# A change to a kernel

A Trainium2 kernel in raw Bass. Each change is traced through the code before it is run; then its result is given, and at the end why.

## The inputs

From the reference program:

~~~python
D_MODEL = 2048
BATCH = 1
SEQ = 256
DEPTH = 1
DEC_BATCH = 1
DEC_SEQ = 32
PAST_LEN = 128
CHUNK = 64
N_META = 16
D_RNN = 2560
N_RNN_BLOCKS = 16
RNN_BLOCK = D_RNN // N_RNN_BLOCKS
CONV_W = 4
LRU_C = 8.0
N_HEADS_M = 8
DV_M = D_MODEL // N_HEADS_M
DQK_M = DV_M // 2
HQK = N_HEADS_M * DQK_M
HV = N_HEADS_M * DV_M
N_GROUPS = 4
EXPERTS_PER_GROUP = 4
N_EXPERTS = N_GROUPS * EXPERTS_PER_GROUP
TOP_K_IN_GROUP = 2
D_EXPERT = 512
IN_SIZES = (D_RNN, D_RNN, HQK, HQK, HV, HV, 2 * N_HEADS_M, D_MODEL, D_MODEL)
N_IN = 2 * D_RNN + 2 * HQK + 2 * HV + 2 * N_HEADS_M + 2 * D_MODEL
EPS = 1e-6
kernel_name = "hawk_mlstm_hmoe_streaming_step"
F32 = jnp.float32
~~~

The reference program's inputs, by name, type and shape:

~~~text
x_prompt: float32 [1, 256, 2048]
x_sample: float32 [1, 32, 2048]
state_rglru_conv: float32 [1, 1, 3, 2560]
state_rglru_h: float32 [1, 1, 2560]
state_mlstm_C: float32 [1, 1, 8, 128, 256]
state_mlstm_n: float32 [1, 1, 8, 128]
state_mlstm_m: float32 [1, 1, 8]
meta_tokens: float32 [16, 2048]
norm1_w: float32 [1, 2048]
w_in: float32 [1, 2048, 15376]
b_gates: float32 [1, 16]
conv_w: float32 [1, 4, 2560]
conv_b: float32 [1, 2560]
rg_a_w: float32 [1, 16, 160, 160]
rg_a_b: float32 [1, 2560]
rg_x_w: float32 [1, 16, 160, 160]
rg_x_b: float32 [1, 2560]
rg_lambda: float32 [1, 2560]
mlstm_norm_w: float32 [1, 2048]
w_proj_rnn: float32 [1, 2560, 2048]
w_proj_mlstm: float32 [1, 2048, 2048]
w_out: float32 [1, 2048, 2048]
norm2_w: float32 [1, 2048]
w_router_group: float32 [1, 2048, 4]
b_router_group: float32 [1, 4]
w_router_expert: float32 [1, 2048, 16]
b_router_expert: float32 [1, 16]
w_exp_gate: float32 [1, 16, 2048, 512]
w_exp_up: float32 [1, 16, 2048, 512]
w_exp_down: float32 [1, 16, 512, 2048]
norm_f_w: float32 [2048]
~~~

## The kernel

This version passes the check below. Parts that the changes do not touch are left out, as marked.

~~~python
def build(nc, A, O):
    import concourse.bass as bass
    from concourse import mybir
    from contextlib import ExitStack
    F32, I32, F32R = mybir.dt.float32, mybir.dt.int32, mybir.dt.float32r
    ACT, ALU, AX = mybir.ActivationFunctionType, mybir.AluOpType, mybir.AxisListType
    P = 128
    NM, DM = A["meta_tokens"].shape
    NP, NS = A["x_prompt"].shape[1], A["x_sample"].shape[1]
    TP = NM + NP
    T = TP + NS
    DR = A["conv_w"].shape[2]
    CW = A["conv_w"].shape[1]
    NB, RB = A["rg_a_w"].shape[1], A["rg_a_w"].shape[2]
    NH, DQK, DV = A["state_mlstm_C"].shape[2:]
# ... lines 16 to 22 left out
    TT = [(0, P), (P, P), (2 * P, T - 2 * P)]
    NL = TT[2][1]
    PL = TP - 2 * P
    G = 4
    GT = KR // G
    BG = NB // G
    PADDED = T + 2 * (CW - 1)
    CONV = PADDED - (CW - 1)
    S0 = TP + CW - 1
# ... lines 32 to 37 left out
    CAP = P // 2
    NPAIR = NE // 2
    MAXR = -(-T // CAP)
    ROUND_ROWS = NE * CAP
    SLOTS = MAXR * ROUND_ROWS
    w_in = A["w_in"][0].rearrange("(k p) n -> p k n", p=P)
    w_pr = A["w_proj_rnn"][0].rearrange("(k p) n -> p k n", p=P)
    w_pm = A["w_proj_mlstm"][0].rearrange("(k p) n -> p k n", p=P)
    w_out = A["w_out"][0].rearrange("(k p) n -> p k n", p=P)
    w_eg = A["w_exp_gate"][0].rearrange("e (p k) n -> p e k n", p=P)
# ... lines 48 to 53 stand in the diff
    with ctx:
        place = {}
        def sb(name, shape, dt=F32):
            place[name] = (nc.sbuf_base + 31) // 32 * 32
# ... lines 58 to 60 left out
        def sem(name):
            return ctx.enter_context(nc.semaphore(name))
        def bcast(row):
            return row.partition_broadcast(P)
# ... lines 65 to 68 left out
        BW = 2 * T + 3 * DV
        HB = sb("HB", [P, NH, BW])
        XG = sb("XG", [P, 2 * KR, PADDED])
        ident = sb("ident", [P, P])
        ones = sb("ones", [P, P])
        before = sb("before", [P, P])
        tri = sb("tri", [P, TP])
        trl = sb("trl", [NL, NL])
# ... lines 77 to 80 left out
        AB = sb("AB", [P, GT, CONV])
# ... lines 82 to 84 left out
        hb16 = sb("hb16", [P, 2 * NH])
# ... lines 86 to 88 left out
        HBf = HB[:, :, :].rearrange("p a b -> p (a b)")
# ... lines 90 to 98 left out
        RT = [HB[:, GT + j // 2, HV0 + (j % 2) * 3 * P:HV0 + (j % 2) * 3 * P + CONV] for j in range(GT)]
        tmp = HB[:, NH - 1, HV0 + 3 * P:HV0 + 3 * P + CONV]
# ... lines 101 to 105 left out
        negM, expnm = ml(T), ml(T)
        rows0 = at[0]
        og_s = ml(2 * T)
        DW = T + TP - P - NS + NL
        dw, hh, sq = ml(DW), ml(2 * T), ml(2 * T)
        rd, es, kp, ks = ml(T), ml(T), ml(3 * DQK), ml(DQK)
        selM, selE = ml(T), ml(T)
# ... lines 113 to 117 left out
        small2 = sb("small2", [P, NS])
# ... lines 119 to 121 left out
        sidx = sb("sidx", [CAP, 2, 2], I32)
        sidx_f = sidx[:, :, :].bitcast(F32)
        nrounds = sb("nrounds", [P, 2], I32)
        slot_i = sb("slot_i", [P, 2, 3], I32)
        gidx = sb("gidx", [P, 2], I32)
# ... lines 127 to 129 left out
        bank = [ctx.enter_context(nc.psum_tensor(f"bank{i}", [P, 512], F32)) for i in range(8)]
# ... lines 131 to 134 left out
        SC = [(P, 0, TP, 0), (P, TP, TP - P, P), (NL, TP + TP - P, NL, 2 * P)]
        slot_full = [sem(f"slot_full{b}") for b in range(4)]
        groups_done, dve_evac, act_evac = sem("groups_done"), sem("dve_evac"), sem("act_evac")
        dve_steps, act_steps = sem("dve_steps"), sem("act_steps")
        n0b = sq[:, 0:P]
        diag8 = sb("diag8", [NH, 2 * NH])[:, :]
# ... lines 141 to 146 stand in the diff
        ysb = HBf[:, 3 * DM:5 * DM].rearrange("p (e n) -> p e n", e=2)
        def half(slot, c):
            return slot[:, c * HW:(c + 1) * HW].rearrange("p (k n) -> p k n", k=KE)
        HW = UW // 2
# ... lines 151 to 155 left out
        HC = KE * CAP
# ... lines 157 to 161 left out
        add2 = tri[:, 0:CAP]
        x_high = rounded("x_high", "XNT", 0, KD * T).rearrange("p (k t) -> p k t", k=KD)
        x_low = rounded("x_low", "OG", 0, KD * T).rearrange("p (k t) -> p k t", k=KD)
        hb_rounded = rounded("hb_rounded", "HB", 0, NH * BW).rearrange("p (h n) -> p h n", h=NH)
# ... lines 166 to 175 left out
        wg_high, wg_low = (rounded(f"wg_high{c}", "AB", c * KD * 40, KD * 40).rearrange("p (k n) -> p k n", k=KD) for c in range(2))
        y1 = xntok
        nbf = OGf[:, DM:2 * DM]
        nb2 = [HB[:, 1 + j, 0:4 * P] for j in range(KD // 4)]
# ... lines 180 to 215 left out
        HEAD0 = [60, 66, 72, 78, 84, 90, 94, 98, 102]
# ... lines 217 to 247 left out
        rounds_ready = sem("rounds_ready")
# ... lines 249 to 256 left out
        gate_evac = sem("gate_evac")
        par_loaded = sem("par_loaded")
        gif_done = sem("gif_done")
        rows_t = sem("rows_t")
        gt_mm = sem("gt_mm")
# ... lines 262 to 268 stand in the diff
        h_ready = sem("h_ready")
        sq_h = sem("sq_h")
        pe_ss = sem("pe_ss")
        kp_ready = sem("kp_ready")
# ... lines 273 to 291 left out
        rows_gathered = sem("rows_gathered")
        rows_t_done = sem("rows_t_done")
# ... lines 294 to 319 left out
        y_out = sem("y_out")
        y_free = sem("y_free")
# ... lines 322 to 337 left out
        row_exp = sem("row_exp")
        og_ready = sem("og_ready")
        d_ready = sem("d_ready")
        wi_ready = sem("wi_ready")
# ... lines 342 to 355 left out
        fin_std = sem("fin_std")
        cn_ready = sem("cn_ready")
        vec_ready = sem("vec_ready")
        xr_loaded = sem("xr_loaded")
        xf_loaded = [sem(f"xf_loaded{i}") for i in range(3)]
        x2_stored = sem("x2_stored")
        tokw_ready = sem("tokw_ready")
        sidx_loaded = sem("sidx_loaded")
        adds_begun = sem("adds_begun")
        fin_out = sem("fin_out")
        zeroed = sem("zeroed")
        out_stored = sem("out_stored")
        rows_out = sem("rows_out")
        xn2_stored = sem("xn2_stored")
        perm_written = sem("perm_written")
        idx_loaded = sem("idx_loaded")
        y_stored = sem("y_stored")
        pool_steps = sem("pool_steps")
        def wait_apart(eng, reached, counter, value):
            value = eng.to_reg(value)
            eng.wait_ge(reached, 1)
            eng.wait_ge(counter, value)
# ... lines 378 to 380 left out
            def step(self, ins, beside=None):
                ins.then_inc(self.counter, 1)
                self.n += 1
                if beside is None:
                    self.eng.wait_ge(self.counter, self.base + self.n)
                else:
                    wait_apart(self.eng, beside, self.counter, self.base + self.n)
# ... lines 388 to 395 left out
        def _(sp):
# ... lines 397 to 399 left out
            for name, k in (("norm1_w", KD), ("norm2_w", KD), ("mlstm_norm_w", KD), ("conv_b", KR),
                            ("rg_a_b", KR), ("rg_x_b", KR), ("rg_lambda", KR)):
                sp.dma_start(vstage[r:r + k, 0, :], rows_of(name, k)).then_inc(vec_loaded, 16)
                r += k
            sp.dma_start(vstage[0:CW * KR, 1, :], A["conv_w"][0].rearrange("w (k f) -> (w k) f", k=KR)).then_inc(vec_loaded, 16)
            sp.dma_start(vstage[CW * KR:VB_ROWS, 1, :], A["state_rglru_h"][0].rearrange("a (k f) -> (a k) f", k=KR)).then_inc(vec_loaded, 16)
            sp.dma_start(vstage[0:VC_ROWS - NH, 2, :], A["state_rglru_conv"][0, 0].rearrange("w (k f) -> (w k) f", k=KR)).then_inc(vec_loaded, 16)
            sp.dma_start(vstage[VC_ROWS - NH:VC_ROWS, 2, :], A["state_mlstm_n"][0, 0]).then_inc(vec_loaded, 16)
            def load_params():
                sp.dma_start(wgif[:, :, :], w_in[:, :, C_GIF:C_GIF + 2 * NH]).then_inc(par_loaded, 16)
                sp.dma_start(gates8[:, 2:4], A["b_gates"][0].rearrange("(c h) -> h c", h=NH), allow_slow_non_contiguous=True).then_inc(par_loaded, 16)
                sp.dma_start(gates8[:, 0:1], A["state_mlstm_m"][0].rearrange("a h -> h a"), allow_slow_non_contiguous=True).then_inc(par_loaded, 16)
# ... lines 412 to 421 left out
                    c = C_MG + DM + (n - N_MG) * P
                    return w_in[:, :, c:c + P]
                w, c = (w_pm, n - N_PM) if n < N_OUT else (w_out, n - N_OUT)
                return w[:, :, c * P:(c + 1) * P]
# ... lines 426 to 431 stand in the diff
                short = N_PR <= n < N_MG and (n - N_PR) % 5 == 4
                sp.dma_start(dst.rearrange("p (k n) -> p k n", k=KR - KD if short else KD), chunk(n)).then_inc(slot_full[n % 4], 16)
                if n == 3:
                    load_params()
                if n == KR:
                    sp.dma_start(wrt[:, :, 0:NG], A["w_router_group"][0].rearrange("(k p) n -> p k n", p=P)).then_inc(wrt_loaded, 16)
                    sp.dma_start(wrt[:, :, NG:NG + NE], A["w_router_expert"][0].rearrange("(k p) n -> p k n", p=P)).then_inc(wrt_loaded, 16)
# ... lines 439 to 445 left out
            for b in (0, 2, 1, 3):
                sp.wait_ge(groups_done, G_MOE - 2 if b % 2 == 0 else G_MOE)
                if b == 2:
                    sp.wait_ge(t_split, G_MOE - 1)
                sp.dma_start(unit_view(b, b), expert_unit(slice(0, 1), b)).then_inc(slot_full[b], 16)
            sp.wait_ge(x2_t, KD)
            sp.dma_start(nbf, bcast(A["norm_f_w"])).then_inc(nbf_loaded, 16)
            sp.wait_ge(x2_ready, KD)
            for i, (t, n) in enumerate(TT):
                sp.dma_start(x_rows[t:t + n, :], xtok[0:n, i, :]).then_inc(x2_stored, 16)
            sp.wait_ge(rounds_ready, 1)
            n = sp.value_load(nrounds[0:1, 1:2], min_val=1, max_val=MAXR)
            tail = sp.value_load(nrounds[0:1, 0:1], min_val=NPAIR - 1, max_val=MAXR * NPAIR - 1)
            def unit(t, j, e, k):
                sp.wait_ge(groups_done, t * 12 + (G_MOE + j - 1))
                b = (2 + j) % 4
                sp.dma_start(unit_view(b, k), expert_unit(e, k)).then_inc(slot_full[b], 16)
            def pair(q, turn, after):
                first, second = bass.ds(q * 2, 1), bass.ds(q * 2 + 1, 1)
# ... lines 465 to 483 left out
            for b in range(4):
                wait_apart(sp, rounds_ready, slot_full[b], n * (NPAIR * 3 * 16) + LOADS_MOE[b] * 16)
            wait_apart(sp, rounds_ready, y_stored, n * (NPAIR * 32))
            for i, (t, m) in enumerate(TT):
                sp.dma_start(xtok[0:m, i, :], x_rows[t:t + m, :]).then_inc(xf_loaded[i], 16)
            for i, (r, p0, n) in enumerate([(0, NM, P - NM), (P - NM, 0, P), (2 * P - NM, 0, PL)]):
                sp.wait_ge(fin_out, i + 1)
                sp.dma_start(O["y_p"][0, r:r + n, :], xtok[p0:p0 + n, i, :]).then_inc(rows_out, 16)
            sp.dma_start(O["y_s"][0], xtok[PL:NL, 2, :]).then_inc(rows_out, 16)
            sp.wait_ge(rows_out, 16 * 4)
        @block.tensor
        def _(pe):
# ... lines 496 to 521 left out
            def turn_x(k):
                for i, (t, n) in enumerate(TT):
                    last = pe.transpose(bank[1 + k % 7][:, t:t + n], xntok[0:n, i, k * P:(k + 1) * P], ident[0:n, 0:n])
                last.then_inc(x_transposed, 1)
            pe.wait_ge(vec_ready, 1)
            for _ in range(WARM):
                pe.matmul(bank[0][:, 0:P], ones[:, :], before[:, :], start=True, stop=True)
            for i, (t, n) in enumerate(TT):
                pe.wait_ge(xn_ready, i + 1)
                for k in range(7):
                    last = pe.transpose(bank[1 + k % 7][:, t:t + n], xntok[0:n, i, k * P:(k + 1) * P], ident[0:n, 0:n])
                    if i == 2:
                        last.then_inc(x_transposed, 1)
                for _ in range(KEEP[i]):
                    pe.matmul(bank[0][:, 0:P], ones[:, :], before[:, :], start=True, stop=True)
# ... lines 537 to 559 left out
            def turn_v(n):
                u = V_SEQ[n]
                pe.wait_ge(vt_ready, u + 1)
                for i, (t, m) in enumerate(TT):
                    last = pe.transpose(bank[n % 4][0:m, i * P:(i + 1) * P], vT[u % 2][:, t:t + m], ident[:, :])
                last.then_inc(vt_done, 1)
# ... lines 566 to 577 stand in the diff
                    def left(i, n):
                        return ones[0:n, :] if lt is None else HB[0:n, h, HV0 + i * DV + lt * P:HV0 + i * DV + (lt + 1) * P]
                    pe.matmul(bank[b][:, 0:TP], left(0, P), dw[:, 0:TP], start=True, stop=False)
                    pe.matmul(bank[b][:, P:TP], left(1, P), dw[:, TP:TP + TP - P], start=False, stop=False)
                    c = SC[2][1]
                    pe.matmul(bank[b][:, 2 * P:TP], left(2, NL), dw[0:NL, c:c + PL], start=False, stop=False)
                    pe.matmul(bank[b][:, TP:T], left(2, NL), dw[0:NL, c + PL:c + NL], start=False, stop=False)
                    l0 = n0b if lt is None else c0[:, lt * P:(lt + 1) * P]
                    last = pe.matmul(bank[b][:, TP:T], l0, small2[:, :], start=False, stop=True)
                last.then_inc(pe_num, 1)
            def keys_and_squares(h):
                for i, (t, n) in enumerate(TT):
                    last = pe.transpose(bank[4][0:n, i * P:(i + 1) * P], HB[:, h, T + t:T + t + n], ident[:, :])
                last.then_inc(pe_kt, 1)
                pe.wait_ge(h_ready, h + 1)
                pe.wait_ge(sq_h, h + 1)
                for c in range(2):
                    last = pe.matmul(bank[5][:, 0:T], ones[:, :], sq[:, c * T:(c + 1) * T], start=(c == 0), stop=(c == 1))
                last.then_inc(pe_ss, 1)
            def states(h):
                pe.wait_ge(kp_ready, h + 1)
                for c in range(2):
                    dst = bank[6][:, 0:DV] if c == 0 else bank[7][:, 0:1]
                    for i, (t, n) in enumerate(TT):
                        r_ = HB[0:n, h, HV0 + i * DV:HV0 + (i + 1) * DV] if c == 0 else ones[0:n, 0:1]
                        pe.matmul(dst, kp[0:n, i * DQK:(i + 1) * DQK], r_, start=(i == 0), stop=(i == 2))
                    dst = bank[6][:, DV:2 * DV] if c == 0 else bank[7][:, 1:2]
                    r_ = HB[0:NL, h, HV0 + 2 * DV:HV0 + 3 * DV] if c == 0 else ones[0:NL, 0:1]
                    last = pe.matmul(dst, ks[0:NL, :], r_, start=True, stop=True)
                last.then_inc(pe_cn, 1)
            for n in range(1, N_PR):
# ... lines 609 to 626 left out
                if n == N_GIF + 4:
# ... lines 628 to 631 left out
                    pe.matmul(bank[7][:, 0:2 * NH], ones[0:NH, :], diag8, start=True, stop=True).then_inc(gt_mm, 1)
# ... lines 633 to 641 left out
            for g in range(KD // 4):
                for j in range(4):
# ... lines 644 to 654 left out
                    if g == 0 and j == 1:
# ... lines 656 to 658 left out
                        pe.transpose(bank[6][0:2 * NH, 0:P], nst[:, 0:2 * NH], ident[:, :]).then_inc(st_t, 1)
# ... lines 660 to 729 left out
            for k in range(KD):
# ... lines 731 to 733 left out
                if k % 4 == 3:
                    last.then_inc(first_rows if k < KD - 1 else rows_t_done, 1)
            pe.wait_ge(add2_ready, 1)
            def gather_transpose(p1):
                pe.wait_ge(rows_gathered, (p1 - 1) * 16)
# ... lines 739 to 742 left out
                last.then_inc(rows_t_done, 1)
# ... lines 744 to 779 left out
            def pair(p, more):
# ... lines 781 to 786 left out
                pe.wait_ge(y_out, p(2, 1))
                down(p, 6, 0)
                gate_up(p, 8, 8, 1, 2)
                if more:
                    pe.wait_ge(y_out, p(2, 2))
# ... lines 792 to 802 left out
                else:
                    pe.wait_ge(y_out, p(2, 2))
# ... lines 805 to 809 left out
            pe.wait_ge(rounds_ready, 1)
            nr = pe.value_load(nrounds[0:1, 1:2], min_val=1, max_val=MAXR)
            tail = pe.value_load(nrounds[0:1, 0:1], min_val=NPAIR - 1, max_val=MAXR * NPAIR - 1)
# ... lines 813 to 816 left out
        def _(act):
            own = Steps(act, act_steps)
            def load_x(done):
# ... lines 820 to 823 left out
                act.dma_start(xtok[PL:NL, 2, :], A["x_sample"][0]).then_inc(done[2], 16)
# ... lines 825 to 840 left out
            def split(n):
                act.wait_ge(slot_full[n % 4], (n // 4 + 1) * 16)
                act.activation(high[n % 4], raw[n % 4], ACT.Copy).then_inc(t_split, 1)
# ... lines 844 to 853 left out
            act.activation(AB[:, 0, 0:KR], AB[:, 0, 0:KR], ACT.Exp, scale=-1.0).then_inc(lam_exp, 1)
            def evac(t):
# ... lines 856 to 858 left out
                if kind == "xr":
                    act.activation(XG[:, k, CW - 1:CW - 1 + TP], src[:, 0:TP], ACT.Copy)
                    act.activation(XG[:, k, S0 + CW - 1:PADDED], src[:, TP:T], ACT.Copy).then_inc(act_evac, 1)
                elif kind == "gr":
                    act.activation(XG[:, KR + k, 0:T], src[:, 0:T], ACT.Copy).then_inc(act_evac, 1)
                elif kind == "q":
                    act.activation(HB[:, k, 0:T], src[:, 0:T], ACT.Copy).then_inc(act_evac, 1)
                elif kind == "k":
                    act.activation(HB[:, k, T:2 * T], src[:, 0:T], ACT.Copy, scale=float(DQK) ** -0.5).then_inc(act_evac, 1)
                elif kind == "v":
# ... lines 869 to 871 left out
                    act.activation(vT[u % 2], src[:, 0:T], ACT.Copy).then_inc(vt_ready, 1)
                elif kind == "og":
                    if k % 2 == 0:
                        act.wait_ge(head_done, k // 2)
                    act.activation(og_s[:, k % 2 * T:(k % 2 + 1) * T], src[:, 0:T], ACT.Copy).then_inc(act_evac, 1)
                else:
                    act.activation(HB[:, k // 2, (2 + k % 2) * T:(3 + k % 2) * T], src[:, 0:T], ACT.Copy).then_inc(act_evac, 1)
            def gate_sigmoids(g, first, count):
                if first == 0:
                    act.wait_ge(group_done, g + 1)
                for u in range(first, first + count):
# ... lines 883 to 885 left out
                    act.activation(RT[j] if m == 0 else AB[:, j, :], bank[4 + s % 4][:, 0:CONV], ACT.Sigmoid,
                                   bias=vec[:, b0:b0 + 1]).then_inc(gate_evac, 1)
            def gate_powers(g):
                act.wait_ge(gated, g + 1)
                act.wait_ge(gate_evac, (g + 1) * 2 * GT)
                for j in range(GT):
                    own.step(act.activation(AB[:, j, :], RT[j], ACT.Exp, scale=CL[:, g * GT + j:g * GT + j + 1]))
# ... lines 893 to 895 left out
            def gate_roots(g):
                act.wait_ge(sq_ready, g + 1)
                for j in range(GT):
                    last = act.activation(RT[j], RT[j], ACT.Sqrt, scale=-1.0)
                last.then_inc(sqrt_done, 1)
                act.wait_ge(act_evac, KR + (g + 1) * GT)
# ... lines 902 to 911 stand in the diff
            def squares_of(h):
                act.wait_ge(h_ready, h + 1)
                act.activation(sq, hh, ACT.Square).then_inc(sq_h, 1)
                act.wait_ge(act_evac, EVAC[HEAD0[h] + 1][1])
                act.activation(og_s, og_s, ACT.Sigmoid).then_inc(og_ready, 1)
            def roots_of(h):
                act.wait_ge(vr_ready, h + 1)
                act.activation(rd, rd, ACT.Sqrt).then_inc(sr_ready, 1)
            def split_yr(first, end):
                for k in range(first, end):
                    act.activation(yr_high[:, k, :], XG[:, KR + k, 0:T], ACT.Copy).then_inc(yr_split, 1)
            for n in range(1, N_PR):
# ... lines 924 to 938 left out
                if n == N_GIF - 1:
                    act.wait_ge(wg_zeroed, 1)
                    act.activation(wg_high[:, :, 0:NH], wgif[:, :, 0:NH], ACT.Copy)
                    act.activation(wg_high[:, :, 32:32 + NH], wgif[:, :, NH:2 * NH], ACT.Copy).then_inc(wg_split, 1)
                if n == N_GIF + 1:
                    act.wait_ge(z_abs, 1)
                    act.activation(t0, t0, ACT.Exp, scale=-1.0).then_inc(z_exp, 1)
                if n == N_GIF + 3:
                    act.wait_ge(mrow_ready, 1)
                    act.activation(expnm[0:NH], t1, ACT.Exp, scale=-1.0)
                    act.activation(wp[:, 0:TP], gg[:, 0:TP], ACT.Exp, bias=negM[0:NH, TP - 1:TP])
                    act.activation(ws[:, TP:T], gg[:, TP:T], ACT.Exp, bias=negM[0:NH, T - 1:T])
                    act.activation(gates8[:, 1:2], gates8[:, 0:1], ACT.Exp, bias=negM[0:NH, T - 1:T]).then_inc(row_exp, 1)
# ... lines 952 to 965 left out
            for n in range(N_PR, N_MG):
# ... lines 967 to 973 left out
                if N_PR < n <= N_PR + NH:
                    h = n - N_PR - 1
                    act.activation(HB[:, h, 2 * T:4 * T], HB[:, h, 2 * T:4 * T], ACT.Sigmoid).then_inc(mg_ready, 1)
# ... lines 977 to 979 left out
            for n in range(N_MG, N_PM):
# ... lines 981 to 986 left out
                act.activation(ym_high[:, k, :], HB[:, k // 2, (k % 2) * T:(k % 2 + 1) * T], ACT.Copy).then_inc(ym_split, 1)
            def split_mixed(i):
                act.wait_ge(dve_evac, EVAC[T_PM + i][1])
                act.activation(x_high[:, i, :], HB[:, i // 2, (2 + i % 2) * T:(3 + i % 2) * T], ACT.Copy).then_inc(mix_split, 1)
            for n in range(N_PM, N_OUT):
# ... lines 992 to 994 left out
                if n == N_PM + 1:
                    act.wait_ge(groups_done, N_PM)
                    load_x_again()
                    act.dma_start(brt[:, 0:NG], bcast(A["b_router_group"][0])).then_inc(nb_loaded, 16)
                    act.dma_start(brt[:, NG:NG + NE], bcast(A["b_router_expert"][0])).then_inc(nb_loaded, 16)
                if n >= N_PM + 2:
                    split_mixed(n - N_PM - 2)
            def copy_turned(i):
# ... lines 1003 to 1005 left out
                act.activation(x2t[i % 4], bank[4 + i % 2][:, 0:T], ACT.Copy).then_inc(xt_ready, 1)
# ... lines 1007 to 1013 left out
            for n in range(N_OUT, G_MOE):
                if n + 2 < G_MOE:
                    split(n + 2)
                if n == N_OUT:
# ... lines 1018 to 1020 left out
                    for j in range(KD // 4):
                        act.dma_start(nb2[j], bcast(A["norm2_w"][0, j * 4 * P:(j + 1) * 4 * P])).then_inc(nb_loaded, 16)
# ... lines 1023 to 1034 left out
            for i, (t, n) in enumerate(TT):
                act.activation(xntok[0:n, i, :], xntok[0:n, i, :], ACT.Copy, scale=small[0:n, 15 + i:16 + i]).then_inc(xn2_ready, 1)
            def split_half(p, s, q, c):
# ... lines 1038 to 1043 left out
                act.activation(w_high[(2 * q + c) % 4], half(w_raw[s % 4], c), ACT.Copy).then_inc(w_split, 1)
# ... lines 1045 to 1051 left out
            act.activation(ex, ex, ACT.Exp).then_inc(exps_e, 1)
            def split_rows(p1, e):
                if p1 is not None:
                    act.wait_ge(rows_t_done, p1)
                if e == 1:
                    act.wait_ge(xs_ready[0], 1 if p1 is None else p1)
                for b in range(4):
                    if p1 is None:
                        act.wait_ge(first_rows if b < 3 else rows_t_done, b + 1 if b < 3 else 1)
                    act.activation(xs[:, 4 * b:4 * b + 4, e, 0:CAP],
                                   bank[b][:, :].rearrange("p (k e c) -> p k e c", k=4, e=2)[:, :, e, :], ACT.Copy).then_inc(xs_high, 1)
            def copy_gu(p, s, e, c):
                act.wait_ge(groups_done, p(12, G_MOE + s + 1))
                act.activation(gu[:, c, :].rearrange("p (k q) -> p q k", k=KE),
                               bank[4 + c][:, 0:DE].rearrange("p (q k) -> p q k", k=KE), ACT.Copy).then_inc(gu_copied, 1)
# ... lines 1067 to 1103 left out
            act.wait_ge(rows_t_done, 1)
# ... lines 1105 to 1109 left out
            act.wait_ge(rounds_ready, 1)
            nr = act.value_load(nrounds[0:1, 1:2], min_val=1, max_val=MAXR)
            tail = act.value_load(nrounds[0:1, 0:1], min_val=NPAIR - 1, max_val=MAXR * NPAIR - 1)
# ... lines 1113 to 1122 left out
        def _(v):
# ... lines 1124 to 1138 left out
            v.sem_inc(cn_ready, 1)
# ... lines 1140 to 1147 left out
            v.scalar_tensor_tensor(out=AB[:, 0, 0:KR], in0=lam, scalar=-1.0, in1=lam, op0=ALU.mult, op1=ALU.max).then_inc(lam_abs, 1)
# ... lines 1149 to 1187 left out
            def gate_inputs(g):
                v.wait_ge(gate_evac, (g + 1) * 2 * GT)
                v.tensor_tensor(xc(g), xc(g), AB[:, :, :], ALU.mult).then_inc(gated, 1)
# ... lines 1191 to 1226 left out
            def rows_b():
# ... lines 1228 to 1231 left out
                v.tensor_tensor_scan(bc[:, 0:TP], t1[:, 0:TP], lf[:, 0:TP], 0.0, ALU.mult, ALU.add)
                step(v.tensor_tensor_scan(bc[:, TP:T], t1[:, TP:T], lf[:, TP:T], 0.0, ALU.mult, ALU.add))
            def rows_c():
                step(v.tensor_tensor(gg, li, bc, ALU.subtract))
                v.tensor_tensor_scan(t0[:, 0:TP], gg[:, 0:TP], gg[:, 0:TP], 0.0, ALU.max, ALU.max)
                step(v.tensor_tensor_scan(t0[:, TP:T], gg[:, TP:T], gg[:, TP:T], gates8[:, 0:1], ALU.max, ALU.max))
                v.tensor_scalar(negM[0:NH], t0, -1.0, None, ALU.mult)
                step(v.tensor_tensor(t1, bc, t0, ALU.add))
                v.tensor_copy(gates8[:, 4:5], t1[:, TP - 1:TP])
# ... lines 1241 to 1243 left out
            def rows_d():
                v.wait_ge(row_exp, 1)
                v.tensor_scalar(diag8[:, 0:NH], ident[0:NH, 0:NH], gates8[:, 1:2], None, ALU.mult)
                v.tensor_scalar(diag8[:, NH:2 * NH], ident[0:NH, 0:NH], gates8[:, 0:1], None, ALU.mult).then_inc(rows_t, 1)
            def tokens_of_gates():
# ... lines 1249 to 1251 left out
                v.tensor_copy(hb16[:, :], bank[7][:, 0:2 * NH]).then_inc(gt_ready, 1)
                v.wait_ge(gt_ready, 1)
            def values_in(t):
                v.wait_ge(vt_done, V_SEQ[t] + 1)
                h, c = INDEX[t] // 2, INDEX[t] % 2
                dst = HB[:, h, HV0:HV0 + 3 * DV].rearrange("p (a n) -> p a n", a=3)[:, :, c * P:(c + 1) * P]
                v.tensor_copy(dst[:, 0:2, :], bank[t % 4][:, 0:2 * P].rearrange("p (a n) -> p a n", a=2))
                v.tensor_copy(dst[0:NL, 2, :], bank[t % 4][0:NL, 2 * P:3 * P]).then_inc(dve_evac, 1)
            def state_out(h):
# ... lines 1261 to 1263 left out
                v.scalar_tensor_tensor(out=nst[:, h + NH:h + NH + 1], in0=vec[:, V_N0 + h:V_N0 + h + 1], scalar=hb16[:, h:h + 1],
                                       in1=bank[7][:, 1:2], op0=ALU.mult, op1=ALU.add)
                v.scalar_tensor_tensor(out=cn[:, DV:2 * DV], in0=c0, scalar=hb16[:, h:h + 1], in1=bank[6][:, DV:2 * DV],
                                       op0=ALU.mult, op1=ALU.add).then_inc(cn_ready, 1)
# ... lines 1268 to 1282 stand in the diff
                v.tensor_tensor(dw[:, 0:c], dw[:, 0:c], bank[4][:, 0:c], ALU.mult)
# ... lines 1284 to 1291 stand in the diff
                v.tensor_tensor(hh[:, T:2 * T], bank[7][:, 0:T], rd, ALU.mult).then_inc(h_ready, 1)
            def head_out(h):
                v.wait_ge(pe_kt, h + 1)
                for i, (t, n) in enumerate(TT):
                    v.tensor_scalar(kp[0:n, i * DQK:(i + 1) * DQK], bank[4][0:n, i * P:i * P + DQK],
                                    gtok[0:n, i, h + NH:h + NH + 1], None, ALU.mult)
                v.tensor_scalar(ks[0:NL], bank[4][0:NL, 2 * P:2 * P + DQK],
                                gtok[0:NL, 2, h + 2 * NH:h + 2 * NH + 1], None, ALU.mult).then_inc(kp_ready, 1)
                v.wait_ge(pe_ss, h + 1)
                v.wait_ge(h_ready, h + 1)
                v.tensor_scalar(rd, bank[5][:, 0:T], 1.0 / DV, EPS, ALU.mult, ALU.add).then_inc(vr_ready, 1)
                v.wait_ge(sr_ready, h + 1)
                step(v.reciprocal(rd, rd))
                for c in range(2):
                    last = v.scalar_tensor_tensor(out=hh[:, c * T:(c + 1) * T], in0=hh[:, c * T:(c + 1) * T],
                                                  scalar=vec[:, V_MN + 2 * h + c:V_MN + 2 * h + c + 1], in1=rd,
# ... lines 1308 to 1310 left out
                v.tensor_tensor(HB[:, h, 0:2 * T], og_s, hh, ALU.mult).then_inc(head_done, 1)
# ... lines 1312 to 1518 left out
            for m in range(1, MAXR):
                step(v.scalar_tensor_tensor(out=cmx[:, 1:2], in0=cmx[:, 0:1], scalar=float(m * CAP), in1=cmx[:, 1:2],
                                            op0=ALU.is_gt, op1=ALU.add))
            step(v.tensor_scalar(cmx[:, 0:1], cmx[:, 1:2], float(NPAIR), -1.0, ALU.mult, ALU.add))
            v.tensor_copy(nrounds[:, :], cmx[:, 0:2]).then_inc(rounds_ready, 1)
            v.sem_inc(h_act, 1)
            v.sem_inc(y_out, 1)
# ... lines 1526 to 1532 left out
            def rest_of_rows(p, made, e):
                for b in range(4):
                    v.wait_ge(xs_high, p(8, made + 4 * e + b + 1))
                    last = v.tensor_tensor(xs[:, 4 * b:4 * b + 4, e, CAP:2 * CAP],
                                           bank[b][:, :].rearrange("p (k e c) -> p k e c", k=4, e=2)[:, :, e, :],
                                           xs[:, 4 * b:4 * b + 4, e, 0:CAP].bitcast(F32), ALU.subtract)
# ... lines 1539 to 1543 left out
                v.tensor_copy(hs_high, hf).then_inc(h_steps, 1)
                v.wait_ge(h_steps, p(4, 2 * e + 2))
                v.tensor_tensor(hs_low, hf, hs_high.bitcast(F32), ALU.subtract).then_inc(h_act, 1)
            def results_out(p, s, e):
                v.wait_ge(groups_done, p(12, G_MOE + s + 1))
                if e == 0:
                    v.wait_ge(y_free, p(1, 1))
                    v.wait_ge(sidx_loaded, p(16, 16))
                for b in range(4):
                    last = v.tensor_scalar(ysb[0:CAP, e, b * DE:(b + 1) * DE], bank[b][0:CAP, 0:DE],
                                           sidx_f[:, e, 1:2], None, ALU.mult)
                last.then_inc(y_out, 1)
            def pair(p, more):
                rest_unit(p, 4, 4)
                rest_unit(p, 5, 5)
# ... lines 1559 to 1565 left out
                if more:
# ... lines 1567 to 1597 left out
            v.wait_ge(rounds_ready, 1)
            nr = v.value_load(nrounds[0:1, 1:2], min_val=1, max_val=MAXR)
            tail = v.value_load(nrounds[0:1, 0:1], min_val=NPAIR - 1, max_val=MAXR * NPAIR - 1)
# ... lines 1601 to 1620 left out
        def _(pool):
# ... lines 1622 to 1644 left out
            pool.dma_start(slot_token.rearrange("(p c) o -> p (c o)", p=P), no_token).then_inc(zeroed, 16)
# ... lines 1646 to 1662 left out
            with pool.Fori(0, NH) as h:
                pool.wait_ge(cn_ready, h + 1)
                pool.dma_start(c0, C0[bass.ds(h, 1), :, :].rearrange("a k v -> (a k) v")).then_inc(c0_loaded, 16)
                wait_apart(pool, gt_ready, cn_ready, h + 2)
                pool.dma_start(O["p_C"][0, 0][bass.ds(h, 1), :, :].rearrange("a k v -> (a k) v"), cn[:, 0:DV]).then_inc(cn_stored, 16)
                pool.dma_start(O["s_C"][0, 0][bass.ds(h, 1), :, :].rearrange("a k v -> (a k) v"), cn[:, DV:2 * DV]).then_inc(cn_stored, 16)
# ... lines 1669 to 1676 left out
            pool.tensor_tensor(add2[:, :], ident[:, 0:CAP], ident[:, CAP:P], ALU.add).then_inc(add2_ready, 1)
            for i, (t, n) in enumerate(TT):
                pool.wait_ge(xn2_ready, i + 1)
                pool.dma_start(xn2_rows[t:t + n, :], xntok[0:n, i, :]).then_inc(xn2_stored, 16)
            pool.wait_ge(zeroed, 16)
            pool.wait_ge(rounds_ready, 1)
            pool.wait_ge(tokw_ready, 1)
            for c in range(2):
                for i, (t, n) in enumerate(TT):
                    pool.indirect_dma_start(out=slot_token[:, :], out_offset=bass.IndirectOffsetOnAxis(ap=slot_i[0:n, c, i:i + 1], axis=0),
                                            in_=tokw[0:n, c, i, :], in_offset=None).then_inc(perm_written, 16)
# ... lines 1688 to 1690 left out
            last_row = pool.to_reg(T - 1)
            nr = pool.value_load(nrounds[0:1, 1:2], min_val=1, max_val=MAXR)
            tail = pool.value_load(nrounds[0:1, 0:1], min_val=NPAIR - 1, max_val=MAXR * NPAIR - 1)
            def gather(p, p1):
                pool.dma_start(gidx[:, :], slot_token[bass.ds(p * P, P), :]).then_inc(idx_loaded, 16)
                wait_apart(pool, rounds_ready, idx_loaded, (p1 - 1) * 16)
# ... lines 1697 to 1727 stand in the diff
    import numpy as np
    import concourse.bacc as bacc
    from concourse import mybir
    from concourse.bass_utils import run_bass_kernel_spmd
    nc = bacc.Bacc("TRN2", target_bir_lowering=False, num_devices=1)
    arrays, A, O = {}, {}, {}
    for name, value in inputs.items():
        a = np.ascontiguousarray(value)
        arrays["in_" + name] = a
        A[name] = nc.dram_tensor("in_" + name, a.shape, mybir.dt.from_np(a.dtype), kind="ExternalInput").ap()
# ... lines 1738 to 1743 left out
    for key, shape in shapes.items():
        O[key] = nc.dram_tensor("out_" + key, tuple(shape), mybir.dt.float32, kind="ExternalOutput").ap()
# ... lines 1746 to 1748 left out
~~~

## The check

Each version is built for the chip and then run in the instruction-level simulator with its race detector on. The run must end, and the outputs must be finite and agree with the reference within bounds. A version can fail by a data race, a semaphore race, a deadlock, NaN or inf, wrong values, a read of memory that it has not written, or a refusal by the build. The simulator fills memory that was never written with NaN and refuses most reads of bytes that still belong to an earlier tile. The race detector takes semaphore waits and drains, with what follows from them, as order. Queue order serves between TensorE's matmuls and transposes, except in the row-tile case below; on another engine it does not order a compute instruction's write after an earlier compute instruction's read, whatever the distance. It also counts as data races, when nothing orders them, two engines on one PSUM bank and 32-partition quadrant, reads included; two matmuls from different row tiles of one tiling mode into one bank and quadrant; and two Pool instructions in which different Q7 cores both read or both write the same 16 partitions, the cores being counted from each operand's start partition. A wait on an engine's compute instruction covers its earlier compute instructions. Most reads of SBUF or PSUM bytes last written under another tensor's name are refused, padding included.

## Change 1, to the kernel above

~~~diff
--- before.py
+++ after.py
@@ -48,6 +48,7 @@
     w_eu = A["w_exp_up"][0].rearrange("e (p k) n -> p e k n", p=P)
     w_ed = A["w_exp_down"][0].rearrange("e (p k) n -> p e k n", p=P)
     xn2_rows = nc.dram_tensor("xn2_rows", (T, DM), F32)
+    m_rows = nc.dram_tensor("m_rows", (2, NH, T), F32)
     slot_token = nc.dram_tensor("slot_token", (SLOTS + P, 2), I32)
     x_rows = nc.dram_tensor("x_rows", (T, DM), F32)
     ctx = ExitStack()
@@ -141,6 +142,7 @@
         no_token = HBf[:, 2 * BW + 4 * P:2 * BW + 4 * P + (SLOTS + P) // P * 2].bitcast(I32)
         x2t = [AB[:, :, :].rearrange("p a b -> p (a b)")[:, j * T:(j + 1) * T] for j in range(4)]
         nst_rows = AB[:, GT - 1, 0:P]
+        negb, expb = ([AB[:, :, :].rearrange("p a b -> p (a b)")[:, (2 * c + a) * T:(2 * c + a + 1) * T] for a in range(2)] for c in range(2))
         iota_row = tri[:, CAP:CAP + P]
         rows = HBf[:, 0:DM]
         xs = rounded("xs", "HB", DM, 2 * DM).rearrange("p (k e c) -> p k e c", k=KD, e=2)
@@ -262,7 +264,8 @@
         gt_ready = sem("gt_ready")
         pe_scores = sem("pe_scores")
         sw_ready = sem("sw_ready")
-        es_ready = sem("es_ready")
+        m_stored = sem("m_stored")
+        mb_loaded = [sem(f"mb_loaded{a}") for a in range(2)]
         c0_loaded = sem("c0_loaded")
         pe_num = sem("pe_num")
         pe_kt = sem("pe_kt")
@@ -426,6 +429,17 @@
             for i in range(3):
                 sp.wait_ge(x_loaded[i], 16 * X_PARTS[i])
             for n in range(G_MOE):
+                if n == HEAD0[0] + 2:
+                    sp.wait_ge(row_exp, 1)
+                    sp.dma_start(m_rows[0], negM[0:NH]).then_inc(m_stored, 16)
+                    sp.dma_start(m_rows[1], expnm[0:NH]).then_inc(m_stored, 16)
+                for h in range(NH):
+                    if n == HEAD0[h] + 3:
+                        sp.wait_ge(m_stored, 32)
+                        if h >= 2:
+                            sp.wait_ge(h_ready, h - 1)
+                        sp.dma_start(negb[h % 2], bcast(m_rows[0, h])).then_inc(mb_loaded[h % 2], 16)
+                        sp.dma_start(expb[h % 2], bcast(m_rows[1, h])).then_inc(mb_loaded[h % 2], 16)
                 if n >= 4:
                     sp.wait_ge(groups_done, n - 3)
                 dst = ringf[:, n % 4 * CWORDS:(n % 4 + 1) * CWORDS]
@@ -566,12 +580,10 @@
             def scores(h):
                 pe.wait_ge(sel_ready, h + 1)
                 for m, c, n, t in SC:
-                    pe.matmul(bank[4][0:m, c:c + n], HB[:, h, T + t:T + t + m], HB[:, h, t:t + n], start=True, stop=True)
-                pe.matmul(bank[5][:, 0:T], ones[0:NH, :], selM[0:NH], start=True, stop=True)
-                pe.matmul(bank[6][:, 0:T], ones[0:NH, :], selE[0:NH], start=True, stop=True).then_inc(pe_scores, 1)
+                    last = pe.matmul(bank[4][0:m, c:c + n], HB[:, h, T + t:T + t + m], HB[:, h, t:t + n], start=True, stop=True)
+                last.then_inc(pe_scores, 1)
             def numerators(h):
                 pe.wait_ge(sw_ready, h + 1)
-                pe.wait_ge(es_ready, h + 1)
                 pe.wait_ge(c0_loaded, (h + 1) * 16)
                 pe.wait_ge(dve_evac, 2 * h + 2)
                 for b, lt in ((5, None), (6, 0), (7, 1)):
@@ -902,10 +914,8 @@
                 c = XG[:, KR + g * GT:KR + (g + 1) * GT, 0:T]
                 act.activation(c, c, ACT.Gelu_apprx_tanh).then_inc(gelu_done, 1)
             def weights_of(h):
-                act.wait_ge(pe_scores, h + 1)
-                act.activation(es, bank[6][:, 0:T], ACT.Copy).then_inc(es_ready, 1)
                 act.wait_ge(d_ready, h + 1)
-                act.activation(small2[:, :], bank[5][:, TP:T], ACT.Exp, bias=hb16[:, h + NH:h + NH + 1]).then_inc(wi_ready, 1)
+                act.activation(small2[:, :], negb[h % 2][:, TP:T], ACT.Exp, bias=hb16[:, h + NH:h + NH + 1]).then_inc(wi_ready, 1)
                 for i, (rows_, c, n, t) in enumerate(SC):
                     last = act.activation(dw[0:rows_, c:c + n], dw[0:rows_, c:c + n], ACT.Exp, bias=gtok[0:rows_, i, h:h + 1])
                 last.then_inc(w_ready, 1)
@@ -1268,15 +1278,15 @@
             def select(h):
                 if h > 0:
                     v.wait_ge(cn_ready, h + 1)
-                v.tensor_scalar(selM[0:NH], negM[0:NH], ident[0:NH, h:h + 1], None, ALU.mult)
-                v.tensor_scalar(selE[0:NH], expnm[0:NH], ident[0:NH, h:h + 1], None, ALU.mult)
                 v.tensor_scalar(n0b, ones[:, :], vec[:, V_N0 + h:V_N0 + h + 1], None, ALU.mult).then_inc(sel_ready, 1)
             def decay_weights(h):
+                v.wait_ge(mb_loaded[h % 2], 32 * (h // 2 + 1))
+                nm = negb[h % 2]
+                v.tensor_tensor(dw[:, 0:TP], nm[:, 0:TP], tri[:, 0:TP], ALU.add)
+                v.tensor_tensor(dw[:, TP:2 * TP - P], nm[:, P:TP], tri[:, 0:TP - P], ALU.add)
+                c = SC[2][1]
+                v.tensor_tensor(dw[0:NL, c:c + NL], nm[0:NL, 2 * P:T], trl[:, :], ALU.add).then_inc(d_ready, 1)
                 v.wait_ge(pe_scores, h + 1)
-                v.tensor_tensor(dw[:, 0:TP], bank[5][:, 0:TP], tri[:, 0:TP], ALU.add)
-                v.tensor_tensor(dw[:, TP:2 * TP - P], bank[5][:, P:TP], tri[:, 0:TP - P], ALU.add)
-                c = SC[2][1]
-                v.tensor_tensor(dw[0:NL, c:c + NL], bank[5][0:NL, 2 * P:T], trl[:, :], ALU.add).then_inc(d_ready, 1)
                 v.wait_ge(wi_ready, h + 1)
                 v.tensor_tensor(small2[:, :], small2[:, :], HB[:, h, TP:T], ALU.mult)
                 v.wait_ge(w_ready, h + 1)
@@ -1284,8 +1294,7 @@
                 v.tensor_tensor(dw[0:NL, c:c + NL], dw[0:NL, c:c + NL], bank[4][0:NL, c:c + NL], ALU.mult).then_inc(sw_ready, 1)
             def divide(h):
                 v.wait_ge(pe_num, h + 1)
-                v.wait_ge(es_ready, h + 1)
-                step(v.scalar_tensor_tensor(out=rd, in0=bank[5][:, 0:T], scalar=-1.0, in1=es, op0=ALU.mult, op1=ALU.max))
+                step(v.scalar_tensor_tensor(out=rd, in0=bank[5][:, 0:T], scalar=-1.0, in1=expb[h % 2], op0=ALU.mult, op1=ALU.max))
                 step(v.tensor_tensor(rd, rd, bank[5][:, 0:T], ALU.max))
                 step(v.reciprocal(rd, rd))
                 v.tensor_tensor(hh[:, 0:T], bank[6][:, 0:T], rd, ALU.mult)
@@ -1697,31 +1706,40 @@
                 pool.indirect_dma_start(out=rows, out_offset=None, in_=xn2_rows[:, :],
                                         in_offset=bass.IndirectOffsetOnAxis(ap=gidx[:, 0:1], axis=0),
                                         bounds_check=last_row, oob_is_err=False).then_inc(rows_gathered, 16)
-            pool.sem_inc(y_free, 1)
+            def places(p):
+                pool.dma_start(sidx[:, :, :], slot_token[bass.ds(p * P, P), :].rearrange("(e c) o -> c e o", e=2)).then_inc(sidx_loaded, 16)
+            def add_rows(e):
+                pool.sem_inc(adds_begun, 1)
+                pool.indirect_dma_start(out=x_rows[:, :], out_offset=bass.IndirectOffsetOnAxis(ap=sidx[:, e, 0:1], axis=0),
+                                        in_=ysb[0:CAP, e, :], in_offset=None, bounds_check=last_row, oob_is_err=False,
+                                        compute_op=ALU.add).then_inc(y_stored, 16)
             def store(p, more):
+                pool.wait_ge(y_out, p * 2 + 2)
+                add_rows(0)
                 if more:
-                    pool.wait_ge(rows_t_done, p + 1)
-                    gather(p + 1, p + 2)
-                pool.dma_start(sidx[:, :, :], slot_token[bass.ds(p * P, P), :].rearrange("(e c) o -> c e o", e=2)).then_inc(sidx_loaded, 16)
-                for e in range(2):
-                    if e == 0:
-                        pool.wait_ge(y_out, p * 2 + 2)
-                    else:
-                        first_stored, second_out = pool.to_reg(p * 32 + 16), pool.to_reg(p * 2 + 3)
-                        pool.wait_ge(rounds_ready, 1)
-                        pool.wait_ge(y_stored, first_stored)
-                        pool.wait_ge(y_out, second_out)
-                    pool.sem_inc(adds_begun, 1)
-                    pool.indirect_dma_start(out=x_rows[:, :], out_offset=bass.IndirectOffsetOnAxis(ap=sidx[:, e, 0:1], axis=0),
-                                            in_=ysb[0:CAP, e, :], in_offset=None, bounds_check=last_row, oob_is_err=False,
-                                            compute_op=ALU.add).then_inc(y_stored, 16)
+                    pool.wait_ge(rows_t_done, p + 2)
+                    gather(p + 2, p + 3)
+                first_stored, second_out = pool.to_reg(p * 32 + 16), pool.to_reg(p * 2 + 3)
+                pool.wait_ge(rounds_ready, 1)
+                pool.wait_ge(y_stored, first_stored)
+                pool.wait_ge(y_out, second_out)
+                add_rows(1)
+                if more:
+                    places(p + 1)
                 pool.wait_ge(y_stored, p * 32 + 32)
                 pool.sem_inc(y_free, 1)
+            pool.sem_inc(y_free, 1)
+            places(0)
+            pool.dma_start(gidx[:, :], slot_token[P:2 * P, :]).then_inc(idx_loaded, 16)
+            pool.wait_ge(idx_loaded, 16)
+            pool.indirect_dma_start(out=rows, out_offset=None, in_=xn2_rows[:, :],
+                                    in_offset=bass.IndirectOffsetOnAxis(ap=gidx[:, 0:1], axis=0),
+                                    bounds_check=last_row, oob_is_err=False).then_inc(rows_gathered, 16)
             with pool.Fori(0, tail) as p:
                 store(p, True)
             store(tail, False)
             wait_apart(pool, rounds_ready, y_stored, nr * (NPAIR * 32))
-            wait_apart(pool, rounds_ready, rows_gathered, tail * 16)
+            wait_apart(pool, rounds_ready, rows_gathered, tail * 16 + 16)
             pool.wait_ge(cn_stored, 32 * NH)
             pool.wait_ge(out_stored, 16 * 8)
 def kernel(**inputs):
~~~

### Trace

**Step 1. Hunks in order.**
1. `m_rows`, a new DRAM scratch (2, NH, T).
2. `negb`, `expb`: four T-wide views of `AB`.
3. `es_ready` goes; `m_stored` and `mb_loaded[2]` come.
4. SP stores `negM` and `expnm` at n = 62, and broadcasts one row of each per head at n = HEAD0[h] + 3.
5. PE `scores` loses its bank 5 and 6 matmuls; `numerators` loses its `es_ready` wait.
6. ACT `weights_of` loses the `es` copy and the `pe_scores` wait; `small2` now comes from `negb`.
7. DVE `select` loses two products; `decay_weights` adds before the `pe_scores` wait.
8. DVE `divide` takes `expb` for `es`.
9. Pool: `sidx` load, row gather and add are reordered; the gather runs one pair earlier; the final `rows_gathered` count rises by 16.

**Step 2. Space and names.** T = 16 + 256 + 32 = 304, PADDED = 310, CONV = 307, KR = 20, GT = 5. `AB` holds 1535 floats per partition. The views use 0..1216, and `nst_rows` starts at 4 * 307 = 1228, so they are disjoint. `wg_high` and `wg_low` also cover `AB` (0..1280) under other names. Does a DMA overwrite them while PE reads? The first broadcast follows `sp.wait_ge(m_stored, 32)`, after `row_exp`, which ACT gives after `mrow_ready`, computed from the gate projection. The `wg` reads lie behind that chain. The bytes read as `negb` are written under `AB` itself. The last RG-LRU use of `AB` is in omitted lines, but `wg` already needs the region before N_GIF.

**Step 3. Source rows.** Are `negM` and `expnm` complete at the store? `expnm` is the first of four ACT activations, the last of which increments `row_exp`, so the wait covers it. `negM` is written by DVE in `rows_c` ahead of `mrow_ready`, whose own line is omitted. The two stores give `m_stored` exactly 32, and the reads of `m_rows` follow it. `bcast` of a one-dimensional row gives [128, 304], matching the view.

**Step 4. Buffer reuse by head.** h = 0 and h = 1 load at n = 63 and 69 into different halves. h = 2 loads at n = 75 into half 0 after `h_ready` >= 1. That increment ends `divide(0)`, which reads `expb[0]`; earlier DVE reads are covered, and the ACT read of `negb[0]` precedes `wi_ready`, which DVE waited on. h = 7 loads at n = 101 after `h_ready` >= 6, head 5. The counts are 32, 64, 96, 128 per half, and `32 * (h // 2 + 1)` asks just that. The next pair of increments cannot begin before the previous count is consumed, so no partial count can meet a wait.

**Step 5. Could SP stall everything?** At n = 63 SP has passed only `groups_done` >= 59 (for n = 62), so head 0's loads need no result of head 0. At n = 75 head 0 must have divided, with chunks up to 74 already issued; HEAD0[1] is 66. At n = 101 head 5 began at 90. The loops that place the head functions are partly omitted, but the printed spacing shows no cycle. N_GIF is omitted too; the `row_exp` wait at n = 62 needs it a few chunks below head 0, which the use of `hb16` by head 0 suggests.

**Step 6. Lost waits in the heads.** `dw` is now written before `pe_scores(h)`. Might PE still read `dw` for head h-1? `divide(h-1)` waits `pe_num` >= h on DVE beforehand, so those reads are done. `small2` on ACT loses its `pe_scores` wait, but `d_ready(h)` comes from DVE after the same `pe_num`. Bank 4 is still read only after `v.wait_ge(pe_scores, h + 1)`. Bank 6 had an ACT reader that is gone; `numerators` writes banks 5 to 7 after `sw_ready(h)`, later than the old bank 5 write in `scores`. The new additions have SBUF inputs both starting at partition 0, with widths 272, 144 and 48 agreeing on both sides.

**Step 7. Values.** `ones[0:NH]` times the selected row gave row h in every partition; the broadcast gives the same row. `divide` reads `expb` on DVE after its own `mb_loaded` wait.

**Step 8. Pool: gather counts.** Initial gather: `idx_loaded` = 16, pair 1. Trip p = 0 waits `rows_t_done` >= 2, so pair 1 is turned, then `gather(2, 3)` waits 32. Last trip p = tail - 1 waits tail + 1 and gathers pair tail + 1, one past the end. With MAXR = 5, pair 40 reads `slot_token` rows 5120..5247, and the tensor has 5120 + 128 rows, all filled by the `no_token` store, so it fits. The total is tail + 1 gathers, matching `tail * 16 + 16`. The initial gather lacks the old `rows_t_done` >= 1 wait; `rows` is HB 0..2048, and whether the first-pair transposes read there lies in omitted lines.

**Step 9. Pool: waits in `store`.** The trip p = 0 wait `y_out` >= 2 is met by DVE's e = 0 result, since `sidx_loaded` = 16 from `places(0)` and `y_free` = 1. PE's visible next-pair work waits `y_out` p(2, 2), which is also met. No step before `rows_t_done` 2 visibly needs the second add, so no cycle shows.

**Step 10. Pool: `sidx`.** What orders the reload against its readers? For p = 0:
- `add_rows(0)` uses `sidx[:, 0, 0:1]`; `pool.wait_ge(y_stored, first_stored)` at 16 closes it.
- DVE reads `sidx_f[:, 1, 1:2]`; `y_out` >= 3 closes it.
- `add_rows(1)` issues the indirect DMA with `ap=sidx[:, e, 0:1]`, e = 1, and increments `y_stored` on completion.
- `places(p + 1)` comes next, a DMA writing all of `sidx[:, :, :]`.
- Only then comes `pool.wait_ge(y_stored, p * 32 + 32)`.

So the write to `sidx[:, 1, 0]` follows the indirect DMA's index read with only Pool queue order between them. The old code put this load in the next trip, after the `y_stored` wait for 32. Might queue order do? The check says that on an engine other than TensorE queue order does not order a compute instruction's write after an earlier compute instruction's read, and the Trainium skill's DMA page says the ordering available is the completion semaphore, not the same queue. The Trainium skill does not say when the Q7 cores have finished reading an indirect DMA's indices, so a detector that counts that read as done at issue would let this by. Since tail is at least 7, the sequence runs on every execution.

**Step 11. Weighing.** The head part closes: its riskiest access, the reload of `negb[h % 2]`, is held by `sp.wait_ge(h_ready, h - 1)`. The open place is `places(p + 1)` between `add_rows(1)` and its completion wait, a write after read on `sidx` that no semaphore orders, from the first trip on. The forecast is a data race there, with doubt only about how the index read is timed.

Verdict before the run: it fails with a data race (chance of passing: 34 in 100).

### Result

The version failed with a data race.

~~~text
RaceCondition: Single-core race (core 0)
WRITE(sidx) without proper synchronization with prior op READ(sidx) that updates y_stored to 32, but this WRITE only waited on y_stored >= 16. The current op is SDMA packets on SWDGE queue 0 (qPoolDynamic) engines 0,1,2,3,4,5,6,7,8,9,10,11,12,13,14,15 (#113 on engine 0).
Prior Instruction I-14965 :  PL DMACopy out=[dt.float32@x_rows_set:[[2048, 304], [1, 2048]]] in=[dt.float32@HB_set+8192:[[11008, 64], [1, 2048]], dt.int32@sidx_set+2:[[4, 64], [1, 1]], R[Pool_val_303_14903]] queue=qPoolDynamic mode=Copy oob_is_err=False cce_op=AluOpType.add single_packet=False ant_dge_precooked=False  update:S[y_stored]+=16
Current Instruction I-14974 :  PL DMACopy out=[dt.int32@sidx_set:[[4, 64], [2, 2], [1, 2]], R64[Pool_bcreg0_lo:Pool_bcreg0_hi]] in=[dt.int32@slot_token_set:R[Pool_tmp_14972][[2, 64], [128, 2], [1, 2]], R64[Pool_bcreg0_lo:Pool_bcreg0_hi]] queue=qPoolDynamic mode=Copy oob_is_err=True cce_op=AluOpType.bypass single_packet=False ant_dge_precooked=False  update:S[sidx_loaded]+=16
~~~

## Trying a fix

Step 10 found this fault: the WRITE(sidx) is the load in `places(p + 1)`, the READ(sidx) is the index read of `add_rows(1)`, whose `y_stored` reaches 32, and the write waited only for 16. The load has to stand behind the wait for `p * 32 + 32`.

~~~diff
--- before.py
+++ after.py
@@ -1725,8 +1725,8 @@
                 pool.wait_ge(y_out, second_out)
                 add_rows(1)
+                pool.wait_ge(y_stored, p * 32 + 32)
+                pool.sem_inc(y_free, 1)
                 if more:
                     places(p + 1)
-                pool.wait_ge(y_stored, p * 32 + 32)
-                pool.sem_inc(y_free, 1)
             pool.sem_inc(y_free, 1)
             places(0)
~~~

The reload now follows completion of both adds, and `y_out` >= 3 still covers the DVE reads, so `sidx` closes. DVE waits for `sidx_loaded` as well as `y_free`, and neither then needs a result of the next pair, so no cycle arises; counts stay the same. The early gather and the head part ran before the reported write without complaint. What remains open is later trips, the surplus gather of pair tail + 1 and the final values; a second fault there is unlikely. Chance of passing: 90 in 100.

The patched version passed the check.

The run confirms that waiting for both adds before the reload closes the race, and the check finds no second fault behind it; the patched version was not run on a chip. The patch cures the fault. It gives up the overlap of the index reload with the second add, and keeps the early gather and the head part, neither of which was tested alone. Between the `y_stored` wait and `pool.sem_inc(y_free, 1)` would also do for the reload.

## Why change 1 failed

The deciding rule comes from the message: to the race detector, the index read of an indirect DMA lasts until its completion semaphore reaches its value, so a wait for the preceding add does not cover it. Before the change the load stood in the next trip, behind the trip-end wait.

Harm on a chip is unclear: if the indices are read before the later load lands, nothing is lost.

The trace in hindsight. The forecast was right, and step 10 decided it. The result settles its doubt: the checker holds the index read open until `y_stored` completes, and the patched version passes with the reload behind that wait.

Recounted and holding: `AB` views 0..1216 against 1228, `mb_loaded` 32 to 128, slot rows 5120..5247, and `tail * 16 + 16`. In step 4, "The next pair of increments cannot begin before the previous count is consumed" holds through `h_ready`, since SP loads a half again only after `divide(h - 2)`, which follows DVE's `mb_loaded` wait.

Steps 2, 3, 5 and 8 rest partly on left-out lines, as they say. So do steps 4, 6 and 9, since the calls that order the head and pair functions stand in such lines.

To carry over. When a reload of an index tile is moved earlier, check that it follows the completion wait of every earlier indirect DMA that takes its offsets from that tile, not just the wait for the preceding one.
